# A small float32r matmul pair ahead of the tensor engine's main loop, with the SBUF tensors and semaphores rearranged to hold it

A Trainium2 kernel in raw Bass, reviewed for correctness before it was run.

## The reference

~~~python
import jax, jax.numpy as jnp
from jax import lax
import numpy as np
import math
D_MODEL = 1024
BATCH = 1
SEQ = 1024
DEPTH = 2
N_HEADS = D_MODEL // 128
QK_NOPE_DIM = 64
QK_ROPE_DIM = 32
QK_HEAD_DIM = QK_NOPE_DIM + QK_ROPE_DIM
V_HEAD_DIM = 64
ATTN_WIDTH = N_HEADS * V_HEAD_DIM
Q_LORA_RANK = D_MODEL // 4
KV_LORA_RANK = D_MODEL // 4
ROPE_THETA = 10000.0
Q_BLOCK = 128
FOURIER_WIDTH = D_MODEL // 2
FOURIER_GROUP_DIM = 128
N_FOURIER_GROUPS = FOURIER_WIDTH // FOURIER_GROUP_DIM
N_BRANCHES = 2
NORM_EPS = 1e-6
IN_WIDTH = (Q_LORA_RANK + KV_LORA_RANK + QK_ROPE_DIM + ATTN_WIDTH
            + 2 * FOURIER_WIDTH + N_BRANCHES * D_MODEL)
def _rms_norm(x, g):
    xf = x.astype(jnp.float32)
    y = xf * lax.rsqrt(jnp.mean(xf * xf, axis=-1, keepdims=True) + NORM_EPS)
    return (y * g.astype(jnp.float32)).astype(x.dtype)
def _rope_tables(seq_len, dtype):
    half = QK_ROPE_DIM // 2
    inv_freq = ROPE_THETA ** (-jnp.arange(half, dtype=jnp.float32) / half)
    pos = jnp.arange(seq_len, dtype=jnp.float32)
    ang = pos[:, None] * inv_freq[None, :]
    return jnp.cos(ang).astype(dtype), jnp.sin(ang).astype(dtype)
def _apply_rope(x, cos, sin):
    half = QK_ROPE_DIM // 2
    x1, x2 = x[..., :half], x[..., half:]
    c, s = cos[:, None, :], sin[:, None, :]
    return jnp.concatenate([x1 * c - x2 * s, x2 * c + x1 * s], axis=-1)
def _split_in(p):
    sizes = [Q_LORA_RANK, KV_LORA_RANK, QK_ROPE_DIM, ATTN_WIDTH,
             FOURIER_WIDTH, FOURIER_WIDTH, D_MODEL]
    idx = []
    acc = 0
    for s in sizes:
        acc += s
        idx.append(acc)
    return jnp.split(p, idx, axis=-1)
def _bidirectional_attention(q, k, v):
    b, h, s, dk = q.shape
    nb = s // Q_BLOCK
    scale = QK_HEAD_DIM ** -0.5
    qb = q.reshape(b, h, nb, Q_BLOCK, dk).transpose(2, 0, 1, 3, 4)
    def one_block(q_blk):
        sc = jnp.einsum('bhqd,bhkd->bhqk', q_blk, k).astype(jnp.float32) * scale
        p = jax.nn.softmax(sc, axis=-1)
        return jnp.einsum('bhqk,bhkd->bhqd', p.astype(v.dtype), v)
    o = lax.map(one_block, qb)
    return o.transpose(1, 2, 0, 3, 4).reshape(b, h, s, V_HEAD_DIM)
def _mla_branch(c_q, c_kv, k_pe, q_latent_g, kv_latent_g, w_uq, w_ukv,
                q_head_g, k_head_g, cos, sin):
    b, s, _ = c_q.shape
    q = (_rms_norm(c_q, q_latent_g) @ w_uq).reshape(b, s, N_HEADS, QK_HEAD_DIM)
    kv = (_rms_norm(c_kv, kv_latent_g) @ w_ukv).reshape(b, s, N_HEADS, QK_NOPE_DIM + V_HEAD_DIM)
    k_nope, v = kv[..., :QK_NOPE_DIM], kv[..., QK_NOPE_DIM:]
    k_pe_h = jnp.broadcast_to(k_pe[:, :, None, :], (b, s, N_HEADS, QK_ROPE_DIM))
    k = jnp.concatenate([k_nope, k_pe_h], axis=-1)
    q = _rms_norm(q, q_head_g)
    k = _rms_norm(k, k_head_g)
    q = jnp.concatenate([q[..., :QK_NOPE_DIM], _apply_rope(q[..., QK_NOPE_DIM:], cos, sin)], axis=-1)
    k = jnp.concatenate([k[..., :QK_NOPE_DIM], _apply_rope(k[..., QK_NOPE_DIM:], cos, sin)], axis=-1)
    o = _bidirectional_attention(q.transpose(0, 2, 1, 3), k.transpose(0, 2, 1, 3),
                                 v.transpose(0, 2, 1, 3))
    return o.transpose(0, 2, 1, 3).reshape(b, s, ATTN_WIDTH)
def _fourier_branch(u):
    b, s, _ = u.shape
    ug = u.astype(jnp.float32).reshape(b, s, N_FOURIER_GROUPS, FOURIER_GROUP_DIM)
    f = jnp.real(jnp.fft.fft2(ug, axes=(1, 3), norm='ortho'))
    return f.reshape(b, s, FOURIER_WIDTH).astype(u.dtype)
def first_inputs(seed: int = 0) -> dict:
    key = jax.random.key(seed)
    ks = jax.random.split(key, 14)
    L, D = DEPTH, D_MODEL
    def nrm(k, shape, fan_in):
        return jax.random.normal(k, shape, jnp.float32) * fan_in ** -0.5
    def gain(k, shape):
        return 1.0 + 0.05 * jax.random.normal(k, shape, jnp.float32)
    return {
        "x": jax.random.normal(ks[0], (BATCH, SEQ, D), jnp.float32),
        "norm_g": gain(ks[1], (L, D)),
        "w_in": nrm(ks[2], (L, D, IN_WIDTH), D),
        "q_latent_g": gain(ks[3], (L, Q_LORA_RANK)),
        "kv_latent_g": gain(ks[4], (L, KV_LORA_RANK)),
        "w_uq": nrm(ks[5], (L, Q_LORA_RANK, N_HEADS * QK_HEAD_DIM), Q_LORA_RANK),
        "w_ukv": nrm(ks[6], (L, KV_LORA_RANK, N_HEADS * (QK_NOPE_DIM + V_HEAD_DIM)), KV_LORA_RANK),
        "q_head_g": gain(ks[7], (L, QK_HEAD_DIM)),
        "k_head_g": gain(ks[8], (L, QK_HEAD_DIM)),
        "w_attn_proj": nrm(ks[9], (L, ATTN_WIDTH, D), ATTN_WIDTH),
        "w_fourier_proj": nrm(ks[10], (L, FOURIER_WIDTH, D), FOURIER_WIDTH),
        "b_merge": 0.1 * jax.random.normal(ks[11], (L, N_BRANCHES, D), jnp.float32),
        "w_out": nrm(ks[12], (L, D, D), D) * (2 * DEPTH) ** -0.5,
    }
def first_block(x, norm_g, w_in, q_latent_g, kv_latent_g, w_uq, w_ukv, q_head_g,
              k_head_g, w_attn_proj, w_fourier_proj, b_merge, w_out):
    _, s, _ = x.shape
    cos, sin = _rope_tables(s, x.dtype)
    for l in range(DEPTH):
        h = _rms_norm(x, norm_g[l])
        p = h @ w_in[l]
        c_q, c_kv, k_pe, z_a, u_f, z_f, g_a, g_f = _split_in(p)
        o_a = _mla_branch(c_q, c_kv, k_pe, q_latent_g[l], kv_latent_g[l], w_uq[l], w_ukv[l],
                          q_head_g[l], k_head_g[l], cos, sin)
        y_a = (o_a * jax.nn.silu(z_a)) @ w_attn_proj[l]
        y_f = (_fourier_branch(u_f) * jax.nn.silu(z_f)) @ w_fourier_proj[l]
        m = (jax.nn.sigmoid(g_a + b_merge[l, 0]) * y_a
             + jax.nn.sigmoid(g_f + b_merge[l, 1]) * y_f)
        x = x + m @ w_out[l]
    return x
DEPTH_2 = 1
D_MIX = D_MODEL
ATT_HEADS = 8
ATT_HEAD_DIM = 64
ATT_WIDTH = ATT_HEADS * ATT_HEAD_DIM
KV_LATENT = 128
IDX_HEADS = 8
IDX_DIM = 32
TOPK_MAX = 256
SSM_WIDTH = D_MIX - ATT_WIDTH
GROUP_CH = 16
N_GROUPS = SSM_WIDTH // GROUP_CH
STATE = 64
DT_MIN = 0.001
DT_MAX = 0.1
LN_EPS = 1e-5
RMS_EPS = 1e-6
DEEPNORM_ALPHA = (2 * DEPTH_2) ** 0.25
DEEPNORM_BETA = (8 * DEPTH_2) ** -0.25
SPLITS = (ATT_WIDTH, KV_LATENT, IDX_HEADS * IDX_DIM, IDX_DIM, IDX_HEADS, ATT_WIDTH, SSM_WIDTH, SSM_WIDTH)
D_IN = sum(SPLITS)
def _split_points():
    pts, acc = [], 0
    for s in SPLITS[:-1]:
        acc += s
        pts.append(acc)
    return pts
def layer_norm(x, g, b):
    xf = x.astype(jnp.float32)
    mu = jnp.mean(xf, axis=-1, keepdims=True)
    var = jnp.mean(jnp.square(xf - mu), axis=-1, keepdims=True)
    y = (xf - mu) * lax.rsqrt(var + LN_EPS) * g.astype(jnp.float32) + b.astype(jnp.float32)
    return y.astype(x.dtype)
def rms_norm(x, g):
    xf = x.astype(jnp.float32)
    y = xf * lax.rsqrt(jnp.mean(jnp.square(xf), axis=-1, keepdims=True) + RMS_EPS)
    return y * g.astype(jnp.float32)
def dsa_attention(q, c_kv, q_idx, k_idx, w_idx, kv_g, w_uk, w_uv):
    bsz, seq, _ = q.shape
    n_sel = min(TOPK_MAX, seq // 4)
    n_blk = seq // Q_BLOCK
    c = rms_norm(c_kv, kv_g)
    qh = q.reshape(bsz, seq, ATT_HEADS, ATT_HEAD_DIM)
    q_lat = jnp.einsum('bshd,hcd->bshc', qh, w_uk).astype(jnp.float32) * (ATT_HEAD_DIM ** -0.5)
    qi = q_idx.reshape(bsz, seq, IDX_HEADS, IDX_DIM).astype(jnp.float32) * (IDX_DIM ** -0.5)
    ki = k_idx.astype(jnp.float32)
    wi = w_idx.astype(jnp.float32) * (IDX_HEADS ** -0.5)
    key_pos = jnp.arange(seq, dtype=jnp.int32)
    neg = jnp.finfo(jnp.float32).min
    def to_blocks(a):
        return jnp.moveaxis(a.reshape(bsz, n_blk, Q_BLOCK, *a.shape[2:]), 1, 0)
    def block(args):
        blk, ql_b, qi_b, wi_b = args
        q_pos = blk * Q_BLOCK + jnp.arange(Q_BLOCK, dtype=jnp.int32)
        causal = key_pos[None, :] <= q_pos[:, None]
        idx_logits = jnp.einsum('bthd,bsd->bths', qi_b, ki)
        index_score = jnp.einsum('bths,bth->bts', jax.nn.relu(idx_logits), wi_b)
        index_score = jnp.where(causal[None], index_score, neg)
        _, sel = lax.top_k(index_score, n_sel)
        valid = sel <= q_pos[None, :, None]
        c_sel = jax.vmap(lambda cb, ib: cb[ib])(c, sel)
        s = jnp.einsum('bthc,btkc->bthk', ql_b, c_sel)
        s = jnp.where(valid[:, :, None, :], s, neg)
        p = jax.nn.softmax(s, axis=-1)
        return jnp.einsum('bthk,btkc->bthc', p, c_sel)
    o_lat = lax.map(block, (jnp.arange(n_blk, dtype=jnp.int32), to_blocks(q_lat), to_blocks(qi), to_blocks(wi)))
    o_lat = jnp.moveaxis(o_lat, 0, 1).reshape(bsz, seq, ATT_HEADS, KV_LATENT)
    out = jnp.einsum('bshc,hcd->bshd', o_lat.astype(w_uv.dtype), w_uv)
    return out.reshape(bsz, seq, ATT_WIDTH).astype(q.dtype)
def _ssm_combine(e_i, e_j):
    a_i, b_i = e_i
    a_j, b_j = e_j
    return a_j * a_i, a_j * b_i + b_j
def s5_branch(u, log_dt, a_re, a_im, b_re, b_im, c_re, c_im, d_skip, w_glu, b_glu):
    bsz, seq, _ = u.shape
    f32 = jnp.float32
    u32 = u.astype(f32).reshape(bsz, seq, N_GROUPS, GROUP_CH)
    lam = lax.complex(a_re.astype(f32), a_im.astype(f32))
    dt = jnp.exp(log_dt.astype(f32))[:, None]
    a_bar = jnp.exp(lam * dt)
    b_bar = ((a_bar - 1.0) / lam)[..., None] * lax.complex(b_re.astype(f32), b_im.astype(f32))
    c_mat = lax.complex(c_re.astype(f32), c_im.astype(f32))
    bu = jnp.einsum('bsgc,gpc->bsgp', u32.astype(jnp.complex64), b_bar)
    a_seq = jnp.broadcast_to(a_bar[None, None], (1, seq, N_GROUPS, STATE))
    _, states = lax.associative_scan(_ssm_combine, (a_seq, bu), axis=1)
    y = jnp.einsum('bsgp,gcp->bsgc', states, c_mat).real + d_skip.astype(f32) * u32
    y = jax.nn.gelu(y.reshape(bsz, seq, SSM_WIDTH))
    h = jnp.einsum('bsc,ce->bse', y, w_glu.astype(f32)) + b_glu.astype(f32)
    val, gate = jnp.split(h, 2, axis=-1)
    return (val * jax.nn.sigmoid(gate)).astype(u.dtype)
def hybrid_layer(x, w_in, kv_g, w_uk, w_uv, log_dt, a_re, a_im, b_re, b_im, c_re, c_im, d_skip, w_glu, b_glu, w_out, ln_g, ln_b):
    proj = jnp.einsum('bsd,de->bse', x, w_in)
    q, c_kv, q_idx, k_idx, w_idx, gate_a, u, gate_s = jnp.split(proj, _split_points(), axis=-1)
    att = dsa_attention(q, c_kv, q_idx, k_idx, w_idx, kv_g, w_uk, w_uv)
    ssm = s5_branch(u, log_dt, a_re, a_im, b_re, b_im, c_re, c_im, d_skip, w_glu, b_glu)
    mixed = jnp.concatenate([att * jax.nn.silu(gate_a), ssm * jax.nn.silu(gate_s)], axis=-1)
    y = jnp.einsum('bse,ed->bsd', mixed, w_out)
    return layer_norm(DEEPNORM_ALPHA * x + y, ln_g, ln_b)
def second_inputs(seed: int = 0) -> dict:
    key = jax.random.key(seed)
    ks = jax.random.split(key, 19)
    f = jnp.float32
    L = DEPTH_2
    nrm = jax.random.normal
    x = nrm(ks[0], (BATCH, SEQ, D_MODEL), f)
    w_in = nrm(ks[1], (L, D_MODEL, D_IN), f) * (D_MODEL ** -0.5)
    kv_norm_g = 1.0 + 0.1 * nrm(ks[2], (L, KV_LATENT), f)
    w_uk = nrm(ks[3], (L, ATT_HEADS, KV_LATENT, ATT_HEAD_DIM), f) * (KV_LATENT ** -0.5)
    w_uv = nrm(ks[4], (L, ATT_HEADS, KV_LATENT, ATT_HEAD_DIM), f) * (KV_LATENT ** -0.5) * DEEPNORM_BETA
    log_dt = jax.random.uniform(ks[5], (L, N_GROUPS), f, minval=math.log(DT_MIN), maxval=math.log(DT_MAX))
    n = jnp.arange(STATE, dtype=f)
    a_re = -0.5 + 0.01 * nrm(ks[6], (L, N_GROUPS, STATE), f)
    a_im = jnp.pi * n + 0.01 * nrm(ks[7], (L, N_GROUPS, STATE), f)
    b_re = nrm(ks[8], (L, N_GROUPS, STATE, GROUP_CH), f) * ((2 * GROUP_CH) ** -0.5)
    b_im = nrm(ks[9], (L, N_GROUPS, STATE, GROUP_CH), f) * ((2 * GROUP_CH) ** -0.5)
    c_re = nrm(ks[10], (L, N_GROUPS, GROUP_CH, STATE), f) * ((2 * STATE) ** -0.5)
    c_im = nrm(ks[11], (L, N_GROUPS, GROUP_CH, STATE), f) * ((2 * STATE) ** -0.5)
    d_skip = nrm(ks[12], (L, N_GROUPS, GROUP_CH), f)
    w_glu = nrm(ks[13], (L, SSM_WIDTH, 2 * SSM_WIDTH), f) * (SSM_WIDTH ** -0.5)
    b_glu = 0.01 * nrm(ks[14], (L, 2 * SSM_WIDTH), f)
    w_out = nrm(ks[15], (L, D_MIX, D_MODEL), f) * (D_MIX ** -0.5) * DEEPNORM_BETA
    ln_g = 1.0 + 0.1 * nrm(ks[16], (L, D_MODEL), f)
    ln_b = 0.01 * nrm(ks[17], (L, D_MODEL), f)
    return {'x': x, 'w_in': w_in, 'kv_norm_g': kv_norm_g, 'w_uk': w_uk, 'w_uv': w_uv,
            'log_dt': log_dt, 'a_re': a_re, 'a_im': a_im, 'b_re': b_re, 'b_im': b_im,
            'c_re': c_re, 'c_im': c_im, 'd_skip': d_skip, 'w_glu': w_glu, 'b_glu': b_glu,
            'w_out': w_out, 'ln_g': ln_g, 'ln_b': ln_b}
def second_block(x, w_in, kv_norm_g, w_uk, w_uv, log_dt, a_re, a_im, b_re, b_im, c_re, c_im, d_skip, w_glu, b_glu, w_out, ln_g, ln_b):
    h = x
    for l in range(DEPTH_2):
        h = hybrid_layer(h, w_in[l], kv_norm_g[l], w_uk[l], w_uv[l], log_dt[l], a_re[l], a_im[l],
                         b_re[l], b_im[l], c_re[l], c_im[l], d_skip[l], w_glu[l], b_glu[l],
                         w_out[l], ln_g[l], ln_b[l])
    return h
def setup_inputs(seed=0):
    out = dict(first_inputs(seed))
    for name, value in second_inputs(seed + 1).items():
        if name != "x":
            out[name + "_2"] = value
    return out
def reference(
    x, norm_g, w_in, q_latent_g, kv_latent_g, w_uq, w_ukv, q_head_g, k_head_g, w_attn_proj,
    w_fourier_proj, b_merge, w_out, w_in_2, kv_norm_g_2, w_uk_2, w_uv_2, log_dt_2, a_re_2,
    a_im_2, b_re_2, b_im_2, c_re_2, c_im_2, d_skip_2, w_glu_2, b_glu_2, w_out_2, ln_g_2, ln_b_2,
):
    x = first_block(
        x, norm_g, w_in, q_latent_g, kv_latent_g, w_uq, w_ukv, q_head_g, k_head_g, w_attn_proj,
        w_fourier_proj, b_merge, w_out,
    )
    return second_block(
        x, w_in_2, kv_norm_g_2, w_uk_2, w_uv_2, log_dt_2, a_re_2, a_im_2, b_re_2, b_im_2,
        c_re_2, c_im_2, d_skip_2, w_glu_2, b_glu_2, w_out_2, ln_g_2, ln_b_2,
    )
_drawn_inputs = setup_inputs
def setup_inputs(seed=0):
    import zlib
    import numpy as np
    out = dict(_drawn_inputs(seed))
    spreads = {}
    factors = {'norm_g': 4.479,
     'q_latent_g': 8.0,
     'kv_latent_g': 8.0,
     'w_uq': 3.597,
     'w_ukv': 3.25,
     'q_head_g': 8.0,
     'k_head_g': 8.0,
     'w_attn_proj': 3.245,
     'b_merge': 8.0,
     'kv_norm_g_2': 8.0,
     'w_uk_2': 3.288,
     'w_uv_2': 2.678,
     'log_dt_2': 64.0,
     'a_re_2': 64.0,
     'a_im_2': 64.0,
     'b_re_2': 64.0,
     'b_im_2': 64.0,
     'c_re_2': 64.0,
     'c_im_2': 64.0,
     'b_glu_2': 64.0,
     'ln_b_2': 5.699}
    for name, (base, spread) in spreads.items():
        noise = np.random.default_rng([zlib.crc32(name.encode()), seed]).standard_normal(out[name].shape)
        drawn = base * np.exp(spread * noise) if base else spread * noise
        out[name] = __import__('jax').numpy.asarray(drawn.astype(out[name].dtype))
    for name, factor in factors.items():
        out[name] = (out[name] * factor).astype(out[name].dtype)
    return out
~~~

## The kernel before

This version passed the check below.

Parts that the change does not touch are left out, as marked.

~~~python
from contextlib import ExitStack
import numpy as np
import concourse.bass as bass
from concourse import mybir
ALU = mybir.AluOpType
ACT = mybir.ActivationFunctionType
AX = mybir.AxisListType
F32 = mybir.dt.float32
P = 128
S = 1024
D = 1024
NT = S // P
KD = D // P
L = 2
H = 8
QL = KVL = 256
NOPE, ROPE, VD = 64, 32, 64
QK = NOPE + ROPE
HR = ROPE // 2
AW = H * VD
FW = 512
FG = FW // P
HF = S // 2 + 1
EPS = 1e-6
C_PE, C_ZA, C_U, C_ZF = 512, 544, 1056, 1568
C_GA, C_GF = 2080, 3104
UNITS = H * NT
N_ROWS = KD + 4 + 2 * KD
ROUND = [1 + 2 * NT, 2 * NT, 8, NT, 4 * NT, NT + 1, 9, NT, 8, 8, 8 * KD, 2 * NT]
FIXED = [UNITS // 2, 0, UNITS // 2, 0, UNITS, UNITS, H, 4 * H]
BANK_USES = [sum((n + 7 - b) // 8 for n in ROUND) + FIXED[b] for b in range(8)]
CHUNKS = [(3, "c"), (1, "u"), (2, "up"), (1, "dft"), (1, "za"), (1, "zf")]
CHUNKS += [(4, f"gate{m}") for m in range(KD)] + [(1, "out0"), (1, "out1")]
W_SLOTS = 2
C_COLS = QL + KVL + ROPE
W_DMAS = [sum(n for n, _ in CHUNKS[s::W_SLOTS]) for s in range(W_SLOTS)]
W_TAKES = [sum(n > 0 for n, _ in CHUNKS[s::W_SLOTS]) for s in range(W_SLOTS)]
KVC = 128
IH, ID = 8, 32
TOPK = 256
CH, NG, NST = 16, 32, 64
SW = CH * NG
CL = 8
NC = S // CL
NPAIR = NG // 2
HP = NPAIR // 4
ALPHA = 2 ** 0.25
LN_EPS = 1e-5
MASKED = -3.0e38
TAKEN = -3.4e38
C2_C, C2_GA, C2_U, C2_GS = 512, 936, 1448, 1960
NIDX = C2_GA - C2_C
# ... lines 53 to 77 left out
        self.layer, self.per, self.start = layer, per, self.n
    def leave(self, layers):
        assert self.n - self.start == self.per, (self.n - self.start, self.per)
        self.layer, self.n = None, self.start + layers * self.per
    def done(self, ins):
        ins.then_inc(self.sem, 1)
        self.n += 1
    def wait(self):
        self.eng.wait_ge(self.sem, self.n if self.layer is None else self.layer * self.per + self.n)
    def link(self, ins):
        self.done(ins)
        self.wait()
def build(nc, a, out, dbg=None):
    with ExitStack() as ctx:
        def sb(name, shape, dt=F32):
            return ctx.enter_context(nc.sbuf_tensor(name, shape, dt))
        def sem(name):
            return ctx.enter_context(nc.semaphore(name))
        PS = ctx.enter_context(nc.psum_tensor("PS", [P, 8, 512], F32))
        hT = sb("hT", [P, KD, S])
        R0 = sb("R0", [P, 8, 1024])
        R1 = sb("R1", [P, 8, 1024])
        R2a = sb("R2a", [P, 4, 1024])
        R2b = sb("R2b", [P, 4, 1024])
        R3a = sb("R3a", [P, 4, 1024])
        R3b = sb("R3b", [P, 4, 1024])
        W = sb("W", [P, W_SLOTS, KD * C_COLS])
        ident = sb("ident", [P, P])
        dft_d = sb("dft_d", [P, 2 * P])
        u_mid = sb("u_mid", [P, FG, P])
        cosT = sb("cosT", [P, NT, HR])
        sinT = sb("sinT", [P, NT, HR])
        eps = sb("eps", [P, 1])
        rows = sb("rows", [P, P])
        pT = sb("pT", [P, N_ROWS])
        gq = sb("gq", [P, QK])
        gk = sb("gk", [P, QK])
        ssx = sb("ssx", [P, NT])
        rsx = sb("rsx", [P, NT])
        ssc = sb("ssc", [P, 2 * NT])
        ssh = sb("ssh", [P, 2, NT, H])
        rsh = sb("rsh", [P, 2, NT, H])
        kpe = sb("kpe", [P, NT, ROPE])
        kro = sb("kro", [P, NT, ROPE])
        rt = sb("rt", [P, 4, NT, HR])
        rtp = sb("rtp", [P, 4, NT, HR])
        negm = sb("negm", [P, UNITS])
        rsum = sb("rsum", [P, UNITS])
        rinv = sb("rinv", [P, UNITS])
        mark = sb("mark", [P, 1])
        epsl = sb("epsl", [P, 1])
        x1 = R1
        xn = [R2a[:, t, :] if t < 4 else R2b[:, t - 4, :] for t in range(NT)]
        c_tok = R2a[:, :, :].rearrange("p a b -> p (a b)").rearrange("p (t c) -> p t c", t=NT)
        cT = R2b
        uT = R3a
        fold = R3b[:, :, :].rearrange("p a b -> p (a b)").rearrange("p (g e s) -> p g e s", g=FG, e=2)
        V = R3a[:, :, :].rearrange("p a b -> p (a b)").rearrange("p (j c) -> p j c", j=NT)
        fT = R3b
        odd = R2a[:, 0:2, :].rearrange("p a b -> p (a b)").rearrange("p (g s) -> p g s", g=FG)
        v_mid = R2a[0:1, 2, 0:512]
        r0 = R0[:, :, :].rearrange("p a b -> p (a b)")
        r1 = R1[:, :, :].rearrange("p a b -> p (a b)")
        q_tok = r0[:, 0:NT * H * QK].rearrange("p (t c) -> p t c", t=NT)
        stage = r0[:, NT * H * QK:NT * H * QK + 2 * NT * QK].rearrange("p (s t c) -> p s t c", s=2, t=NT)
        tmp = r0[:, NT * H * QK:NT * H * QK + 1024].rearrange("p (i c) -> p i c", i=2)
        k_tok = r1[:, 0:4096].rearrange("p (t h c) -> p t h c", t=NT, h=H)
        v_tok = r1[:, 4096:8192].rearrange("p (t h c) -> p t h c", t=NT, h=H)
        r2a = R2a[:, :, :].rearrange("p a b -> p (a b)")
        o_tok = r2a.rearrange("p (t c) -> p t c", t=NT)
        Pb = [R2b[:, 0, :], R2b[:, 1, :]]
        PT = [R2b[:, 2, :], R2b[:, 3, :]]
        qT = [R3a[:, 0, :], R3a[:, 1, :]]
        kT = [R3a[:, 2, :], R3a[:, 3, :]]
        oT = R2b
        mT = R0
        sg = R3a[:, :, :].rearrange("p a b -> p (a b)").rearrange("p (i c) -> p i c", c=512)
        def flat(t):
            return t[:, :, :].rearrange("p a b -> p (a b)")
        r3a, r3b, r2b, hTf = flat(R3a), flat(R3b), flat(R2b), flat(hT)
        xT = hT
        sel, at = [], 0
        for t in range(NT):
            w = (t + 1) * P
            half, lo = (r2a, at) if t < 7 else (r2b, 0)
            sel.append(half[:, lo:lo + w])
            at += w
        c2 = r2b[:, 1024:2048].rearrange("p (t c) -> p t c", t=NT)
        c2T = r2b[:, 2048:3072]
        kiz = r0[:, 0:4096].rearrange("p (i s) -> p i s", i=4)
        qiT = r3a[:, 0:2048].rearrange("p (m s) -> p m s", m=2)
        rl = [r3a[:, 2048:3072], r3a[:, 3072:4096]]
        wtok = ssh[:, 0, :, :]
        m8 = ssc[:, 0:8]
        U = r0[:, 0:4096].rearrange("p (j c) -> p j c", j=CL)
        U4 = r0[:, 0:4096].rearrange("p (g j c) -> p g j c", g=NG, j=CL)
        Y = U
        UT = r0[:, 4096:8192].rearrange("p (g c) -> p g c", g=NG)
        yT = r0[:, 4096:8192].rearrange("p (k s) -> p k s", k=4)
        prow = r3b[:, 3328:3712].rearrange("p (i c) -> p i c", i=3)
# ... lines 178 to 182 left out
        CT = flat(u_mid).rearrange("p (i q c) -> p i q c", i=2, q=NPAIR)
        Bb = rt[:, :, :, :].rearrange("p a b c -> p (a b c)").rearrange("p (i q c) -> p i q c", i=2, q=NPAIR)
        Braw = r3b[:, 1728:2240].rearrange("p (i q c) -> p i q c", i=2, q=NPAIR)
        s5c = gk[:, 0:3 * NPAIR].rearrange("p (i q) -> p i q", i=3)
        apow = kpe[:, :, :].rearrange("p a b -> p (a b)").rearrange("p (i q j) -> p i q j", i=2, q=NPAIR)
        def part(t, lo, f, n=1024):
            return t[:, lo + n * (f % 2):lo + n * (f % 2) + n]
        G = [part(r3b, 0, f).rearrange("p (i q j c) -> p i q j c", i=2, q=HP, j=CL) for f in range(2)]
        st_ = [part(r3b, 0, f).rearrange("p (i q c) -> p i q c", i=2, q=HP) for f in range(2)]
        M1 = [part(r3b, 2048, f).rearrange("p (i q c) -> p i q c", i=2, q=HP) for f in range(2)]
        X = M1
        K16 = [part(r3a, 0, f)[0:CH].rearrange("p (g c) -> p g c", g=2 * HP) for f in range(2)]
        rot = [part(r3a, 0, f).rearrange("p (i q c) -> p i q c", i=2, q=HP) for f in range(2)]
        TT = [part(r3a, 2048, f).rearrange("p (g c) -> p g c", g=2 * HP) for f in range(2)]
        ca_re = [part(r2b, 3072, f, 512).rearrange("p (q i c) -> p q i c", q=HP, i=CL) for f in range(2)]
        ca_ni = [x.rearrange("p (q i c) -> p q i c", q=HP, i=CL) for x in
                 (r2a[:, 3584:4096], rtp[:, :, :, :].rearrange("p a b c -> p (a b c)"))]
        mix = R1
        DT = rinv[0:CH, 0:NG]
        dtmp = kro[0:CH, 0:2 * HP, 0:CH]
        vb = [r3b[:, 0:512], r3b[:, 512:1024]]
        gb = [r3b[:, 1024:1536], r3b[:, 1536:2048]]
        kvg = sinT[:, :, :].rearrange("p a b -> p (a b)")
        qT2 = R3a
        wuk = r3b[:, 2048:2560]
        wukT = CT.rearrange("p i q c -> p (i q c)").rearrange("p (m c) -> p m c", m=4)
        wuv = Bb.rearrange("p i q c -> p (i q c)").rearrange("p (h d) -> p h d", h=H)
        qlT = R0
        Pb2 = [r3b[:, 0:1024], r3b[:, 1024:2048]]
        xt = [r3b[:, 2048:3072], r3b[:, 3072:4096]]
        lng, lnb = r3a[:, 0:1024], r3a[:, 1024:2048]
        att = [r3a[:, 2048:2560], r3a[:, 2560:3072]]
        olT = [r3a[:, 3072:3584], r3a[:, 3584:4096]]
        PT2 = [hTf[:, i * 4096:(i + 1) * 4096].rearrange("p (k c) -> p k c", k=NT) for i in range(2)]
        tri = dft_d[:, 0:P]
        ki4 = r3b[:, 2304:2304 + KD * 4 * ID].rearrange("p (k c) -> p k c", k=KD)
        xres = nc.dram_tensor("xres", (S, D), F32, kind="Internal").ap()
        full = [sem(f"bank_full{b}") for b in range(8)]
        free = [sem(f"bank_free{b}") for b in range(8)]
        w_in_slot = [sem(f"w_loaded{s}") for s in range(W_SLOTS)]
        w_used = [sem(f"w_used{s}") for s in range(W_SLOTS)]
        s_const = sem("constants_loaded")
        s_xin = sem("x_loaded")
        s_par = sem("parameters_loaded")
        s_xsave = sem("x_saved")
        s_xback = sem("x_reloaded")
        s_init = sem("memsets_done")
        s_std = sem("x_std_ready")
        s_xn = sem("x_normed")
        s_hT = sem("hT_ready")
        s_pT = sem("parameters_turned")
        s_c = sem("c_evacuated")
        s_cstd = sem("c_std_ready")
        s_cn = sem("c_normed")
        s_cT = sem("cT_ready")
        s_kpe = sem("kpe_evacuated")
        s_uT = sem("uT_ready")
        s_fold = sem("folded")
        s_V = sem("spectrum_ready")
        s_fT = sem("fT_ready")
        s_sq = sem("head_squares_ready")
        s_ss = sem("head_sums_ready")
        s_q = sem("q_evacuated")
        s_ssall = sem("all_head_sums_ready")
        s_hstd = sem("head_std_ready")
        s_hrs = sem("head_rstd_ready")
        s_stage = sem("qk_staged")
        s_qkT = sem("qkT_ready")
        s_nm = sem("neg_max_ready")
        s_o = sem("head_output_ready")
        s_oT = sem("oT_ready")
        s_silu = sem("silu_ready")
        s_sm = sem("silu_multiplied")
        s_sig = sem("sigmoid_ready")
        s_sigused = sem("sigmoid_used")
        s_mT = sem("mT_ready")
        s_xnew = sem("x_new_ready")
        s2_par = sem("second_parameters_loaded")
        s2_rows = sem("second_rows_loaded")
        s2_ld = sem("log_dt_spread")
        s2_ki = sem("indexer_key_weights_repeated")
        s2_kz = sem("indexer_key_zeros_ready")
        s2_c = sem("second_latent_normed")
        s2_relu = sem("index_relu_ready")
        s2_acc = sem("index_relu_added")
        s2_sel = sem("selection_ready")
        s2_prep = sem("s5_parameters_ready")
        s2_G = sem("s5_input_powers_ready")
        s2_CA = sem("s5_output_powers_ready")
        s2_K = sem("s5_kernel_ready")
        s2_TT = [sem(f"s5_toeplitz_loaded{i}") for i in range(2)]
        s2_TT0 = sem("s5_toeplitz_zeroed")
        s2_R = sem("s5_rotations_ready")
        s2_w = sem("s5_states_turned_back")
        s2_z = sem("s5_scanned")
        s2_X = sem("s5_states_ready")
        s2_glu = sem("glu_ready")
        s2_wk = sem("wuk_loaded")
        s2_wv = sem("wuv_loaded")
        s2_ln = sem("ln_parameters_loaded")
        s2_nm = sem("masked_scores_ready")
        s2_xt = [sem(f"x_tile_loaded{i}") for i in range(2)]
        s2_r = sem("centred_ready")
        s2_sq = sem("ln_std_ready")
        s2_o = sem("out_tile_ready")
        s2_od = [sem(f"out_tile_written{i}") for i in range(2)]
        s_dve = sem("dve_steps")
        s_act = sem("act_steps")
        s_pool = sem("pool_steps")
        s_out = sem("output_written")
        marks = {}
        block = ctx.enter_context(nc.Block())
        @block.tensor
        def _(pe):
            bk = Banks(full, free)
            pe.wait_ge(s_const, 64)
            pe.wait_ge(s_init, 3)
            def begin(b):
                pe.wait_ge(free[b], bk.take(b))
                return PS[:, b, :]
            def weights(l, i):
                s = i % W_SLOTS
                pe.wait_ge(w_in_slot[s], 16 * (l * W_DMAS[s] + sum(n for n, _ in CHUNKS[s:i + 1:W_SLOTS])))
                return W[:, s, :]
            def k_of(slot):
                return slot[:, 0:4096].rearrange("p (k c) -> p k c", k=8)
            with pe.Fori(0, L) as l:
                bk.enter(l)
                pe.wait_ge(s_par, 96 * l + 96)
                b0 = begin(0)
                pe.transpose(b0[:, 0:P], rows[:, :], ident[:, :]).then_inc(full[0], 1)
                hT_free = []
                for t in range(NT):
                    pe.wait_ge(s_xn, l * NT + t + 1)
                    for j in range(2):
                        b = (1 + 2 * t + j) % 8
                        o = begin(b)
                        for k in range(4):
                            f = 4 * j + k
                            mm = pe.transpose(o[:, k * P:(k + 1) * P], xn[t][:, f * P:(f + 1) * P], ident[:, :])
                        mm.then_inc(full[b], 1)
                    hT_free.append((b, bk.count(b)))
                wc = weights(l, 0).rearrange("p (k c) -> p k c", k=8)
                for t in range(NT):
                    pe.wait_ge(free[hT_free[t][0]], hT_free[t][1])
                    b = (2 * t) % 8
                    for lo, hi, o in ((0, QL + ROPE, begin(b)), (QL + ROPE, C_COLS, begin(b + 1))):
                        for k in range(KD):
                            mm = pe.matmul(o[:, 0:hi - lo], hT[:, k, t * P:(t + 1) * P], wc[:, k, lo:hi],
                                           start=(k == 0), stop=(k == 7))
                        mm.then_inc(full[b + (lo > 0)], 1)
                wu = k_of(weights(l, 1))
                for m in range(4):
                    for n in range(2):
                        b = 2 * m + n
                        o = begin(b)
                        for k in range(KD):
                            mm = pe.matmul(o, wu[:, k, m * P:(m + 1) * P], hT[:, k, n * 512:(n + 1) * 512],
                                           start=(k == 0), stop=(k == 7))
                            if m == n == k == 0:
                                mm.then_inc(w_used[0], 1)
                        mm.then_inc(full[b], 1)
                for t in range(NT):
                    pe.wait_ge(s_cn, l * NT + t + 1)
                    o = begin(t % 8)
                    for k in range(4):
                        mm = pe.transpose(o[:, k * P:(k + 1) * P], c_tok[:, t, k * P:(k + 1) * P], ident[:, :])
# ... lines 350 to 370 left out
                for j in range(NT):
                    o = begin(j % 8)
                    e, s0 = j // 4, (j % 4) * P
                    for g in range(FG):
                        og = o[:, g * P:(g + 1) * P]
                        mm = pe.matmul(og, fold[:, g, e, s0:s0 + P], dft_d[:, e * P:(e + 1) * P],
                                       start=True, stop=True)
                        if j == g == 0:
                            mm.then_inc(w_used[0], 1)
                    mm.then_inc(full[j % 8], 1)
                o = begin(0)
                for g in range(FG):
                    mm = pe.matmul(o[0:1, g * P:(g + 1) * P], u_mid[:, g, 0:1], dft_d[:, 0:P], start=True, stop=True)
                mm.then_inc(full[0], 1)
                pe.wait_ge(free[7], bk.count(7))
                pe.wait_ge(free[0], bk.count(0))
                wd = weights(l, 3)[:, 0:KD * HF].rearrange("p (k c) -> p k c", k=8)
                for g in range(FG):
                    gs = slice(g * P, (g + 1) * P)
                    o = begin(g)
                    for j in range(4):
                        pe.matmul(o, V[:, j, gs], wd[:, j, 0:512], start=(j == 0), stop=False)
                    pe.matmul(o, v_mid[:, gs], wd[0:1, 4, 0:512], start=False, stop=True).then_inc(full[g], 1)
                    o = begin(4 + g)
                    for j in range(4, 8):
# ... lines 396 to 398 left out
                for g in range(FG):
                    gs = slice(g * P, (g + 1) * P)
                    for j in range(4):
                        pe.matmul(o[:, g:g + 1], V[:, j, gs], wd[:, j, 512:HF], start=(j == 0), stop=False)
                    mm = pe.matmul(o[:, g:g + 1], v_mid[:, gs], wd[0:1, 4, 512:HF], start=False, stop=True)
                mm.then_inc(full[0], 1)
                def qk_turn(h, i):
# ... lines 406 to 413 left out
                def scores(u):
# ... lines 415 to 421 left out
                    for n in range(2):
                        mm = pe.matmul(PS[:, b + n, :], qT[h % 2][0:QK, t * P:(t + 1) * P],
                                       kT[h % 2][0:QK, n * 512:(n + 1) * 512], start=True, stop=True)
                    mm.then_inc(full[b], 1)
                def p_turn(u):
# ... lines 427 to 434 left out
                def pv(u):
# ... lines 436 to 440 left out
                    for k in range(NT):
                        mm = pe.matmul(PS[:, 6, t * VD:(t + 1) * VD], PT[u % 2][:, k * P:(k + 1) * P],
                                       v_tok[:, k, h, :], start=(k == 0), stop=(k == 7))
                    if t == NT - 1:
# ... lines 445 to 477 left out
                for m in range(KD):
                    g = weights(l, 6 + m)[:, 0:24 * P].rearrange("p (k c) -> p k c", c=P)
                    first = True
                    for n in range(2):
                        for br in range(4):
# ... lines 483 to 512 left out
            for t in range(NT):
                for j in range(2):
                    b = (2 * t + j) % 8
                    o = begin(b)
                    for k in range(4):
                        f = 4 * j + k
                        mm = pe.transpose(o[:, k * P:(k + 1) * P], x1[:, t, f * P:(f + 1) * P], ident[:, :])
                    mm.then_inc(full[b], 1)
            x_done = [bk.count(b) for b in range(8)]
# ... lines 522 to 571 left out
            def s5_kernel(f):
# ... lines 573 to 581 left out
                for i in range(2):
                    o = begin(2 + i)
                    for k in range(HP):
                        q, r_ = k, slice(NST * i, NST * i + NST)
                        qq = f * HP + q
                        for (lo, hi, cr, ci) in ((0, CH, CT[r_, 0, qq, :], CT[r_, 1, qq, :]),
                                                 (CH, P, ca_re[p][r_, q, 0:CL - 1, :], ca_ni[p][r_, q, 0:CL - 1, :])):
                            oo = o[0:CH, k * P + lo:k * P + hi]
                            pe.matmul(oo, Bb[r_, 0, qq, :], cr, start=True, stop=False)
                            mm = pe.matmul(oo, Bb[r_, 1, qq, :], ci, start=False, stop=True)
                    mm.then_inc(full[2 + i], 1)
                marks["kernel", f] = bk.count(3)
            def s5_states(f):
                p = f % 2
                pe.wait_ge(free[1], m1_free[f])
                for i in range(2):
                    o = begin(4 + i)
                    for q in range(HP):
                        for hh in range(2):
                            mm = pe.matmul(o[hh * NST:(hh + 1) * NST, q * NC:(q + 1) * NC],
                                           M1[p][:, i, q, hh * NST:(hh + 1) * NST], UT[:, 2 * (f * HP + q) + hh, :],
                                           start=True, stop=True)
                    mm.then_inc(full[4 + i], 1)
                marks["states", f] = bk.count(5)
            def s5_outputs(f):
# ... lines 607 to 609 left out
                for i in range(2):
                    o = begin(6 + i)
                    for k in range(HP):
                        g = 2 * k + i
                        q, r_ = k, slice(NST * i, NST * i + NST)
                        og = o[:, k * P:(k + 1) * P]
                        pe.matmul(og, UT[:, 2 * HP * f + g, :], TT[p][:, g, :], start=True, stop=False)
                        pe.matmul(og, X[p][r_, 0, q, :], ca_re[p][r_, q, :, :], start=False, stop=False)
                        mm = pe.matmul(og, X[p][r_, 1, q, :], ca_ni[p][r_, q, :, :], start=False, stop=True)
                    mm.then_inc(full[6 + i], 1)
                marks["y", f] = bk.count(7)
            for b in range(8):
                pe.wait_ge(free[b], bk.count(b))
            for v in range((NT - 2) * IH):
# ... lines 624 to 627 left out
                for n in range((w + 511) // 512):
                    mm = pe.matmul(PS[:, b + n, 0:min(512, w - 512 * n)],
                                   qiT[:, h // 4, t * P:(t + 1) * P],
                                   kiz[:, h % 4, n * 512:min(w, n * 512 + 512)], start=True, stop=True)
                    if n == 0 and w > 512 and v == 2 * IH:
                        mm.then_inc(w_used[0], 1)
# ... lines 634 to 706 left out
            for h in range(H):
                for n in range(2):
# ... lines 709 to 711 left out
                    pe.matmul(o, wukT[r_, h // 2, :], qT2[r_, h // 2, n * 512:(n + 1) * 512],
                              start=True, stop=True).then_inc(full[b], 1)
            marks["qlat"] = bk.count(0)
            marks["attention"] = list(bk.n)
# ... lines 716 to 718 left out
            def scores2(u):
# ... lines 720 to 723 left out
                for n in range((w + 511) // 512):
                    mm = pe.matmul(PS[:, b + n, 0:min(512, w - 512 * n)], qlT[:, h, t * P:(t + 1) * P],
                                   c2T[:, n * 512:min(w, n * 512 + 512)], start=True, stop=True)
                mm.then_inc(full[b], 1)
            def p_turn2(u):
# ... lines 729 to 747 left out
            def att_out(t):
                o = begin(7)
                pe.wait_ge(free[6], ol_free[1])
                for h in range(H):
                    mm = pe.matmul(o[:, h * VD:(h + 1) * VD], olT[h // 4][:, (h % 4) * P:(h % 4 + 1) * P], wuv[:, h, :],
                                   start=True, stop=True)
                mm.then_inc(full[7], 1)
            def att_turn(t):
# ... lines 756 to 761 left out
            def out_half(t, n, half):
# ... lines 763 to 766 left out
                wo = k_of(weights2(6 + n)) if t == half == 0 else k_of(W[:, n, :])
                o = begin(6 + n) if half == 0 else PS[:, 6 + n, :]
                for k in range(4 * half, 4 * half + 4):
                    mm = pe.matmul(o, mix[:, k, t * P:(t + 1) * P], wo[:, k, :], start=(k == 0), stop=(k == 7))
# ... lines 771 to 796 left out
        def _(sp):
            sp.dma_start(x1[:, :, :], a["x"][0].rearrange("(t p) d -> p t d", p=P)).then_inc(s_xin, 16)
            sp.dma_start(ident[:, :], a["c_ident"]).then_inc(s_const, 16)
            sp.dma_start(dft_d[:, :], a["c_dft_d"]).then_inc(s_const, 16)
# ... lines 801 to 846 left out
            with sp.Fori(0, L) as l:
# ... lines 848 to 855 left out
                chunk(l, 1)
                sp.dma_start(xres.rearrange("(t p) d -> p t d", p=P), x1[:, :, :]).then_inc(s_xsave, 16)
                for i in range(2, 6):
                    chunk(l, i)
                sp.wait_ge(s_o, l + 1)
                sp.wait_ge(s_xsave, l * 16 + 16)
                sp.dma_start(x1[:, :, :], xres.rearrange("(t p) d -> p t d", p=P)).then_inc(s_xback, 16)
                for i in range(6, len(CHUNKS)):
                    chunk(l, i)
# ... lines 865 to 891 left out
            for i, n in enumerate(["c_re_2", "c_im_2"]):
                for hh in range(2):
                    small(craw[:, 4 * i:4 * i + 4, hh * NST:(hh + 1) * NST],
                          a[n][0].rearrange("g c p -> (g c) p").rearrange("(k r) p -> r k p", r=P), s2_par)
            for i, n in enumerate(["b_re_2", "b_im_2"]):
                small(Braw[:, i], a[n][0].rearrange("(q h) p c -> (h p) q c", h=2), s2_par)
            load2(1, cols(C2_U, SW))
            small(xres.rearrange("(t p) d -> p t d", p=P), x1[:, :, :], s_xsave)
            load2(2, cols(C2_GA, AW))
            for f in range(4):
                if f == 2:
                    load2(3, cols(C2_GS, SW))
                if f >= 2:
                    sp.wait_ge(full[7], marks["y", f - 2])
                sp.wait_ge(s2_K, f + 1)
                for j in range(CL):
                    sp.dma_start(TT[f % 2][j * CH:(j + 1) * CH, :, j * CH:P], K16[f % 2][:, :, 0:(CL - j) * CH]
                                 ).then_inc(s2_TT[f % 2], 16)
            load2(4, lambda slot: [(slot.rearrange("p (k c) -> p k c", k=4),
                                    a["w_glu_2"][0].rearrange("(k p) c -> p k c", p=P))])
            load2(5, cols(0, AW))
            sp.wait_ge(full[7], marks["y", 3])
            small(wuk.rearrange("p (h d) -> p h d", h=H), a["w_uk_2"][0].rearrange("h c d -> c h d"), s2_wk)
            small(wuv, a["w_uv_2"][0].rearrange("h c d -> c h d"), s2_wv)
            for n in range(2):
                load2(6 + n, lambda slot, n=n: [(slot.rearrange("p (k c) -> p k c", k=KD),
                      a["w_out_2"][0, :, n * 512:(n + 1) * 512].rearrange("(k p) c -> p k c", p=P))])
            sp.wait_ge(full[0], marks["qlat"])
            small(lng, a["ln_g_2"][0].partition_broadcast(P), s2_ln)
            small(lnb, a["ln_b_2"][0].partition_broadcast(P), s2_ln)
            sp.wait_ge(s_xsave, 16 * (L + 1))
            for t in range(NT):
                if t >= 2:
                    sp.wait_ge(s2_od[t % 2], 16 * (t // 2))
                small(xt[t % 2], xres[t * P:(t + 1) * P, :], s2_xt[t % 2])
                if t >= 1:
                    sp.wait_ge(s2_o, t)
                    small(out[0, (t - 1) * P:t * P, :], xt[(t - 1) % 2], s2_od[(t - 1) % 2])
            sp.wait_ge(s2_o, NT)
            small(out[0, (NT - 1) * P:, :], xt[(NT - 1) % 2], s2_od[(NT - 1) % 2])
            for i in range(2):
                sp.wait_ge(s2_od[i], 16 * (NT // 2))
        @block.scalar
        def _(act):
            bk = Banks(full, free)
            st = Steps(act, s_act)
            PER = NT + 2 * NT
            act.wait_ge(s_init, 3)
            act.wait_ge(s_xin, 16)
            def arrive(b):
                act.wait_ge(full[b], bk.take(b) + 1)
                return PS[:, b, :]
            with act.Fori(0, L) as l:
                bk.enter(l)
                st.enter(l, PER)
                act.wait_ge(s_xnew, l + 1)
                for t in range(NT):
                    st.link(act.activation(xn[t], x1[:, t, :], ACT.Square, accum_out=ssx[:, t:t + 1]))
                    act.activation(ssx[:, t:t + 1], ssx[:, t:t + 1], ACT.Sqrt, bias=eps[:, :], scale=1.0 / D
                                   ).then_inc(s_std, 1)
                bk.skip(ROUND[0])
                for t in range(NT):
                    b = (2 * t) % 8
                    for j in range(2):
                        o = arrive(b + j)
                        st.done(act.activation(cT[:, j, 0:256], o[:, 0:256], ACT.Square,
                                               accum_out=ssc[:, 2 * t + j:2 * t + j + 1]))
                        act.activation(c_tok[:, t, j * 256:(j + 1) * 256], o[:, 0:256], ACT.Copy)
                        if j == 0:
                            act.activation(kpe[:, t, :], o[:, QL:QL + ROPE], ACT.Copy).then_inc(free[b], 1)
                    st.wait()
                    act.activation(ssc[:, 2 * t:2 * t + 2], ssc[:, 2 * t:2 * t + 2], ACT.Sqrt, bias=eps[:, :],
                                   scale=1.0 / QL).then_inc(free[b + 1], 1)
                for b in range(8):
                    o = arrive(b)
                    act.activation(uT[:, b // 2, (b % 2) * 512:(b % 2 + 1) * 512], o, ACT.Copy).then_inc(free[b], 1)
                bk.skip(ROUND[3])
                for t in range(NT):
                    for j in range(4):
                        i = 4 * t + j
                        b = i % 8
                        o = arrive(b)
                        n_before = l * 4 * NT + i - 1
                        if i >= 2:
                            act.wait_ge(s_ss, n_before)
                        if j < 2:
                            act.activation(q_tok[:, t, j * 4 * QK:(j + 1) * 4 * QK], o[:, 0:4 * QK], ACT.Copy)
                            act.activation(tmp[:, i % 2, 0:4 * QK], o[:, 0:4 * QK], ACT.Square).then_inc(free[b], 1)
                        else:
                            act.activation(tmp[:, i % 2, 0:4 * NOPE].rearrange("p (h c) -> p h c", h=4),
                                           o.rearrange("p (h c) -> p h c", h=4)[:, :, 0:NOPE], ACT.Square
                                           ).then_inc(s_sq, 1)
                for j in range(NT):
                    o = arrive(j)
                    act.activation(V[:, j, :], o, ACT.Copy).then_inc(free[j], 1)
                act.wait_ge(s_ssall, l + 1)
                act.activation(rsh[:, :, :, :], ssh[:, :, :, :], ACT.Sqrt, bias=eps[:, :], scale=1.0 / QK
                               ).then_inc(s_hstd, 1)
                o = arrive(0)
# ... lines 991 to 1004 left out
                for u in range(UNITS + 1):
# ... lines 1006 to 1009 left out
                    if u < UNITS:
                        b = 2 * (u % 2)
                        bk.take(b)
                        act.wait_ge(s_nm, l * UNITS + u + 1)
                        act.activation(Pb[u % 2], PS[:, b:b + 2, :].rearrange("p a c -> p (a c)"), ACT.Exp,
                                       bias=negm[:, u:u + 1], accum_out=rsum[:, u:u + 1]).then_inc(free[b], 1)
                    if 1 <= u % NT <= 4 and u // NT + 1 < H:
# ... lines 1017 to 1044 left out
            def flat_bank(b, lo, hi):
                return PS[:, b:b + 2, :].rearrange("p a c -> p (a c)")[:, lo:hi]
            for t in range(NT):
                b = (2 * t) % 8
# ... lines 1049 to 1164 left out
            def ln_std(t):
                act.wait_ge(s2_r, t + 1)
                st.link(act.activation(r2b[:, 3072:4096], xt[t % 2], ACT.Square, accum_out=rsx[:, t:t + 1]))
                act.activation(rsx[:, t:t + 1], rsx[:, t:t + 1], ACT.Sqrt, bias=epsl[:, :], scale=1.0 / D
                               ).then_inc(s2_sq, 1)
            for u in range(H * NT):
# ... lines 1171 to 1208 left out
        def _(dve):
            bk = Banks(full, free)
            st = Steps(dve, s_dve)
            PER = 1 + NT + NT + 4 + 2 * NT + 9 + H
# ... lines 1213 to 1220 left out
            def arrive(b):
                dve.wait_ge(full[b], bk.take(b) + 1)
                return PS[:, b, :]
            with dve.Fori(0, L) as l:
                bk.enter(l)
# ... lines 1226 to 1231 left out
                def norm(t):
                    dve.wait_ge(s_std, l * NT + t + 1)
                    st.link(dve.reciprocal(rsx[:, t:t + 1], ssx[:, t:t + 1]))
                    dve.tensor_scalar(xn[t], x1[:, t, :], rsx[:, t:t + 1], None, ALU.mult).then_inc(s_xn, 1)
                norm(0)
                for t in range(NT):
# ... lines 1238 to 1325 left out
                for u in range(UNITS + 1):
                    if u < UNITS:
                        b = 2 * (u % 2)
                        arrive(b)
                        if u % NT == NT - 1:
                            sums_ready.append(bk.count(b))
                        dve.tensor_reduce(negm[:, u:u + 1], PS[:, b:b + 2, :].rearrange("p a c -> p (a c)"), AX.X,
                                          ALU.max, negate=True).then_inc(s_nm, 1)
                    if u >= 1:
                        o = arrive(4)
# ... lines 1336 to 1340 left out
                dve.wait_ge(free[6], bk.count(6))
                dve.memset(mark[:, :], 0.0).then_inc(s_o, 1)
                bk.skip(ROUND[7])
                for b in range(8):
# ... lines 1345 to 1365 left out
                for n in range(2):
                    for t in range(NT):
                        o = arrive(t)
                        xx = x1[:, t, n * 512:(n + 1) * 512]
                        dve.tensor_tensor(xx, xx, o, ALU.add).then_inc(free[t], 1)
                for b in range(8):
                    dve.wait_ge(free[b], bk.count(b))
                dve.memset(mark[:, :], 0.0).then_inc(s_xnew, 1)
            bk.leave(L)
            st.leave(L)
            dve.memset(epsl[:, :], LN_EPS).then_inc(s_init, 1)
            dve.wait_ge(s2_rows, 16 * 7)
            dve.tensor_copy(prow[0:NPAIR, 0, :].rearrange("q (h p) -> q h p", h=2),
# ... lines 1379 to 1408 left out
            ROUNDER = 1.5 * 2.0 ** 23
            def exp(dst, src):
# ... lines 1411 to 1421 left out
                ts(p, p, 1.0, None, ALU.add)
                ki = v("eki").bitcast(mybir.dt.int32)
                ts(ki, k, 127.0, 8388608.0, ALU.add, ALU.mult)
                tt(dst, p, v("eki"), ALU.mult)
            def sincos(sn, cs, z):
# ... lines 1427 to 1467 left out
                tt(cs, x2, m, ALU.mult)
            dt_, zr, zi = v("dt"), v("zr"), v("zi")
            exp(dt_, lam[:, 0, :])
            tt(zr, lam[:, 1, :], dt_, ALU.mult)
# ... lines 1472 to 1628 left out
            for u in range(H * NT):
# ... lines 1630 to 1635 left out
                if u >= 2:
                    bp = 2 * (u % 2)
                    dve.wait_ge(full[4 + (((u - 2) // H) >= 4)], bk.count(4 + (((u - 2) // H) >= 4)))
                dve.tensor_tensor_reduce(Pb2[u % 2][:, 0:w], PS[:, b:b + 2, :].rearrange("p a c -> p (a c)")[:, 0:w],
                                         sel[t], -1.0, 3.4e38, ALU.add, ALU.min, negm[:, u:u + 1]).then_inc(s2_nm, 1)
                if u >= 1:
# ... lines 1642 to 1668 left out
        def _(pool):
# ... lines 1670 to 1765 left out
            def rotations(f):
                p = f % 2
                pool.wait_ge(s2_TT[f % 2], 16 * CL * (f // 2 + 1))
                R = rot[p]
# ... lines 1770 to 1803 left out
            def rotate(f):
                p = f % 2
                R = rot[p]
# ... lines 1807 to 1875 left out
def kernel(**inputs):
# ... lines 1877 to 1880 left out
    for name, v in {**inputs, **tables()}.items():
        v = np.ascontiguousarray(v)
        arrays[f"in_{name}"] = v
        a[name] = nc.dram_tensor(f"in_{name}", v.shape, mybir.dt.from_np(v.dtype), kind="ExternalInput").ap()
    out = nc.dram_tensor("out_0", (1, S, D), F32, kind="ExternalOutput").ap()
# ... lines 1886 to 1889 left out
~~~

## The change

The version runs a float32r matmul in the two-block kernel without touching its arithmetic. The scalar engine rounds four columns of x into a new float32r tensor `frt`, and the tensor engine multiplies it by itself twice into a corner of PSUM bank 0 before the layer loop. A semaphore `s_frt` carries both handovers. To keep the SBUF and semaphore budgets level, `mark` and `epsl` become two columns of one tensor `me`, and `s_c` gives its place to `s_frt`.

~~~diff
--- before.py
+++ after.py
@@ -123,10 +123,11 @@
         rtp = sb("rtp", [P, 4, NT, HR])
         negm = sb("negm", [P, UNITS])
         rsum = sb("rsum", [P, UNITS])
         rinv = sb("rinv", [P, UNITS])
-        mark = sb("mark", [P, 1])
-        epsl = sb("epsl", [P, 1])
+        frt = sb("frt", [P, 4], mybir.dt.float32r)
+        me = sb("me", [P, 2])
+        mark, epsl = me[:, 0:1], me[:, 1:2]
         x1 = R1
         xn = [R2a[:, t, :] if t < 4 else R2b[:, t - 4, :] for t in range(NT)]
         c_tok = R2a[:, :, :].rearrange("p a b -> p (a b)").rearrange("p (t c) -> p t c", t=NT)
         cT = R2b
@@ -230,9 +231,9 @@
         s_std = sem("x_std_ready")
         s_xn = sem("x_normed")
         s_hT = sem("hT_ready")
         s_pT = sem("parameters_turned")
-        s_c = sem("c_evacuated")
+        s_frt = sem("frt")
         s_cstd = sem("c_std_ready")
         s_cn = sem("c_normed")
         s_cT = sem("cT_ready")
         s_kpe = sem("kpe_evacuated")
@@ -296,8 +297,12 @@
         def _(pe):
             bk = Banks(full, free)
             pe.wait_ge(s_const, 64)
             pe.wait_ge(s_init, 3)
+            pe.wait_ge(s_frt, 1)
+            pe.matmul(PS[0:4, 0, 0:4], frt[:, :], frt[:, :], start=True, stop=True)
+            pe.matmul(PS[0:4, 0, 0:4], frt[:, :], frt[:, :], start=True, stop=True).then_inc(s_frt, 1)
+            pe.wait_ge(s_frt, 2)
             def begin(b):
                 pe.wait_ge(free[b], bk.take(b))
                 return PS[:, b, :]
             def weights(l, i):
@@ -937,8 +942,9 @@
             st = Steps(act, s_act)
             PER = NT + 2 * NT
             act.wait_ge(s_init, 3)
             act.wait_ge(s_xin, 16)
+            act.activation(frt[:, :], x1[:, 0, 0:4], ACT.Copy).then_inc(s_frt, 1)
             def arrive(b):
                 act.wait_ge(full[b], bk.take(b) + 1)
                 return PS[:, b, :]
             with act.Fori(0, L) as l:
~~~

## The check

The check is the build for the chip, then a run in the instruction-level simulator with its race detector on. The run must end, and the outputs must be finite and agree with the reference within bounds. The ways it can end:

A. it passes
B. a data race: two accesses to the same memory (SBUF, PSUM or DRAM) that nothing orders, a PSUM bank conflict among them
C. a semaphore race: a wait that different increments can meet, or an increment or clear that is not ordered with a wait and can change what the wait sees
D. deadlock or hang: instructions wait on each other for ever, whether the build finds the cycle, the simulator stops, or the run times out
E. NaN or inf turns up in an output or on the way
F. wrong values: finite, but they differ from the reference by more than the check allows
G. a read of memory that was never written or still holds another tile's data, or an access out of bounds
H. the build refuses the kernel: no space, an operand or instruction that the hardware rules do not allow, or a check of the builder such as low-precision accumulation
I. the chip stops the program with an error

## The review, before the run

**PSUM bank 0.** The new writes go to `PS[0:4, 0, 0:4]`. The next writer is `b0 = begin(0)` with the parameter transpose, on the same engine and behind `pe.wait_ge(s_frt, 2)`. That wait is met only when the second matmul has completed.
- No other engine touches bank 0 before `full[0]` rises, and the new matmuls raise neither `full` nor `free`. All `Banks` counts therefore stay as they were.
- Nobody reads the 4x4 result. The next user of those columns is a transpose that overwrites them, so no stale accumulation follows.

**The two matmuls against each other.** Both write the same 16 words with `start=True, stop=True` and no wait between them. The Trainium skill's page "TensorE: Matmul & The Clock Gate" says matmuls start and finish in program order. The kernel's K loops already write one region back to back without waits. This is safe unless the detector treats a restarted group differently from an accumulating one.

**`frt`.** Its one writer is `act.activation(frt[:, :], x1[:, 0, 0:4], ACT.Copy).then_inc(s_frt, 1)`, which covers all 128 partitions and 4 columns. Its one reader is PE, behind `pe.wait_ge(s_frt, 1)`. It is never rewritten, so there is no reuse hazard and no unwritten read.

**The read of `x1`.** It follows `act.wait_ge(s_xin, 16)`, and the load adds exactly 16. Later writers of R1 are `k_tok`/`v_tok`, the `xback` reload, the residual add and the second block's `mix`. All of them depend on PE work that comes after PE's wait on `s_frt`, so the read is ordered before them. The `xres` save only reads.

**`s_frt` counts.** It receives one increment from ACT and one from PE, both outside `Fori`. PE's increment comes after its own wait for 1, so only ACT can meet that wait. The wait for 2 needs both. There is no clear and no trip dependence.

**Deadlock.** ACT needs `s_init` at 3 and the x load. The x load is the first SP instruction, and PE already waited for the same `s_init`. Nothing in that chain waits on PE.

**Removal of `s_c`.** A leftover use would be a name error. The ACT loop that evacuates c is shown whole. It increments `free[b]`, `free[b + 1]` and the step semaphore, never `s_c`. A waiter in the hidden lines would already have hung the passing version, unless another engine raised it.

**`mark` and `epsl` in `me`.** Both are `[P, 1]` fp32 columns at element offsets 0 and 1, with disjoint bytes. Uses such as `mark[:, :]` and `bias=epsl[:, :]` work on a slice, as `negm[:, u:u + 1]` already does as a bias. Concurrent access to neighbouring columns already happens in `ssx`, so a byte-accurate detector stays quiet.

**SBUF space.**
- The seven large buffers take 163840 bytes per partition and `W` takes 34816. The small tensors came to 14076, for a total of 212732.
- The Trainium skill's page "SBUF — State Buffer" leaves 224 − 16 KiB, about 208 KiB.
- Two 4-byte tensors become one of 16 and one of 8, giving 212748 unpadded. With 32- or 64-byte padding the footprint is unchanged.
- At 64 bytes it is exactly full before and after, which explains the merge.

**float32r rules.** This is the place that deserves the least trust, since no other matmul here uses the type.
- Both operands are float32r, with K=128, M=4 and N=4. The innermost counts are even and of unit step, the output starts at partition 0, and the destination is fp32.
- The operand is produced by an instruction whose output type is float32r, so it is rounded on write rather than viewed through a cast of unrounded fp32.
- The remaining risk is a builder rule on this type that the code does not reveal.

**Numerics.** The x values are finite and the product is discarded. No existing operand changes type, and no output path changes.

Chances: A 0.80, B 0.05, C 0.01, D 0.02, E 0.01, F 0.01, G 0.01, H 0.08, I 0.01.
Forecast: A

## The result

The version passed the check.

## An earlier try

An earlier version of this change failed with a data race:

~~~text
RaceCondition: Single-core race (core 0)
WRITE(mark) without proper synchronization with prior op WRITE(mark) which is DVE instruction #747, but this WRITE is only synchronized with DVE instructions through #746.
Prior Instruction I-10110 : DVE Memset wait:S[bank_free7]>=R[DVE_tmp_10084] out=[dt.float32@mark_set:[[1, 128], [1, 1]]] mode=Const constant=0  update:S[x_new_ready]++1
Current Instruction I-10113 : DVE Memset out=[dt.float32@mark_set:[[1, 128], [1, 1]]] mode=Const constant=925353388  update:S[memsets_done]++1
~~~

From that version to this one:

~~~diff
--- before.py
+++ after.py
@@ -118,22 +118,21 @@
         ssh = sb("ssh", [P, 2, NT, H])
         rsh = sb("rsh", [P, 2, NT, H])
         kpe = sb("kpe", [P, NT, ROPE])
         kro = sb("kro", [P, NT, ROPE])
         rt = sb("rt", [P, 4, NT, HR])
         rtp = sb("rtp", [P, 4, NT, HR])
         negm = sb("negm", [P, UNITS])
         rsum = sb("rsum", [P, UNITS])
         rinv = sb("rinv", [P, UNITS])
-        frt = sb("frt", [P, 8], mybir.dt.float32r)
-        mark = sb("mark", [P, 1])
-        epsl = mark
-        epsl = mark
+        frt = sb("frt", [P, 4], mybir.dt.float32r)
+        me = sb("me", [P, 2])
+        mark, epsl = me[:, 0:1], me[:, 1:2]
         x1 = R1
         xn = [R2a[:, t, :] if t < 4 else R2b[:, t - 4, :] for t in range(NT)]
         c_tok = R2a[:, :, :].rearrange("p a b -> p (a b)").rearrange("p (t c) -> p t c", t=NT)
         cT = R2b
         uT = R3a
         fold = R3b[:, :, :].rearrange("p a b -> p (a b)").rearrange("p (g e s) -> p g e s", g=FG, e=2)
         V = R3a[:, :, :].rearrange("p a b -> p (a b)").rearrange("p (j c) -> p j c", j=NT)
         fT = R3b
         odd = R2a[:, 0:2, :].rearrange("p a b -> p (a b)").rearrange("p (g s) -> p g s", g=FG)
@@ -294,20 +293,20 @@
         s_out = sem("output_written")
         marks = {}
         block = ctx.enter_context(nc.Block())
         @block.tensor
         def _(pe):
             bk = Banks(full, free)
             pe.wait_ge(s_const, 64)
             pe.wait_ge(s_init, 3)
             pe.wait_ge(s_frt, 1)
-            pe.matmul(PS[0:8, 0, 0:8], frt[:, :], frt[:, :], start=True, stop=True)
-            pe.matmul(PS[0:8, 0, 0:8], frt[:, :], frt[:, :], start=True, stop=True).then_inc(s_frt, 1)
+            pe.matmul(PS[0:4, 0, 0:4], frt[:, :], frt[:, :], start=True, stop=True)
+            pe.matmul(PS[0:4, 0, 0:4], frt[:, :], frt[:, :], start=True, stop=True).then_inc(s_frt, 1)
             pe.wait_ge(s_frt, 2)
             def begin(b):
                 pe.wait_ge(free[b], bk.take(b))
                 return PS[:, b, :]
             def weights(l, i):
                 s = i % W_SLOTS
                 pe.wait_ge(w_in_slot[s], 16 * (l * W_DMAS[s] + sum(n for n, _ in CHUNKS[s:i + 1:W_SLOTS])))
                 return W[:, s, :]
             def k_of(slot):
@@ -938,19 +937,19 @@
             for i in range(2):
                 sp.wait_ge(s2_od[i], 16 * (NT // 2))
         @block.scalar
         def _(act):
             bk = Banks(full, free)
             st = Steps(act, s_act)
             PER = NT + 2 * NT
             act.wait_ge(s_init, 3)
             act.wait_ge(s_xin, 16)
-            act.activation(frt[:, :], x1[:, 0, 0:8], ACT.Copy).then_inc(s_frt, 1)
+            act.activation(frt[:, :], x1[:, 0, 0:4], ACT.Copy).then_inc(s_frt, 1)
             def arrive(b):
                 act.wait_ge(full[b], bk.take(b) + 1)
                 return PS[:, b, :]
             with act.Fori(0, L) as l:
                 bk.enter(l)
                 st.enter(l, PER)
                 act.wait_ge(s_xnew, l + 1)
                 for t in range(NT):
                     st.link(act.activation(xn[t], x1[:, t, :], ACT.Square, accum_out=ssx[:, t:t + 1]))
~~~

## Which parts matter

Each of these was run through the same check:

- the change without its part at lines 300 to 300 (from `def begin(b):`) of the kernel before: passed the check
- the change without its part at lines 941 to 941 (from `def arrive(b):`) of the kernel before: deadlocked ("DeadlockException: Deadlock detected! / simulate(): machine quiescent with 15 timeline(s) still parked — deadlock: /   core 0 I-12016: parked on SemWait { wait: SyncWait { sync_type: semaphore, id: 144, ant_name: Some("head_rstd_ready"), wait_mode: sem_ge_reg, wait_value: None, wait_reg: Some("Pool_tmp_12013") }, receive_overhead_ns: 35 }")

## Why

The added work is closed on itself, and the orderings on `frt`, `s_frt` and bank 0 are visible in shown lines. Some later writers of R1, such as those of `k_tok` and `v_tok`, stand in lines left out.

**The `mark` and `epsl` columns.** At the end of each trip of the layer loop, DVE runs `dve.memset(mark[:, :], 0.0).then_inc(s_xnew, 1)`, and after the loop `dve.memset(epsl[:, :], LN_EPS).then_inc(s_init, 1)`. In the source, only the loop's end, `bk.leave(L)` and `st.leave(L)` stand between them. The body of `Steps.leave` is shown and has no wait. That of `Banks.leave` is left out, but the message of the earlier try shows that no wait there covers the first memset. What keeps the pair legal is `mark, epsl = me[:, 0:1], me[:, 1:2]`, which gives them disjoint bytes of one tensor.

The earlier try had `epsl = mark`. The detector refused it: the second write "is only synchronized with DVE instructions through #746", while the first was #747. The two semaphores updated in the message, `x_new_ready` and `memsets_done`, match these two memsets. The constant 925353388 is the bit pattern of 1e-5, which is `LN_EPS`. Being on one engine did not order the two writes for this check. Two columns of one tensor passed; one shared column is the race.

**`frt`.** ACT writes it once, in `act.activation(frt[:, :], x1[:, 0, 0:4], ACT.Copy).then_inc(s_frt, 1)`. PE reads it only after `pe.wait_ge(s_frt, 1)`. The read of `x1` follows `act.wait_ge(s_xin, 16)`.

**`s_frt` counts.** The first increment can come only from ACT, because PE's increment sits on the second matmul, after PE's own wait for 1. `pe.wait_ge(s_frt, 2)` needs both. All of it stands outside `Fori`, so no trip count enters.

The run without the ACT part shows how much hangs on that one increment. In code order, PE's wait for 1 stands before its loop, and before every transpose and every increment of a `full` semaphore. The only instruction that could satisfy the wait was the removed one. PE therefore stops there, and ACT can get no further in the loop than its first `o = arrive(b + j)`. The printed message names a Pool timeline parked on `head_rstd_ready`. That is a consequence further down the chain; PE's own entry is not in the text shown.

**PSUM bank 0.** The pair writes `PS[0:4, 0, 0:4]` before any `begin`. It touches neither `full` nor `free`, so the bank counts are unchanged. The next user, `b0 = begin(0)`, is on the same engine and behind the wait for 2, and nothing reads the small product. The run without the PE part also passed, so no output depends on it.

**What is not settled.**
- The passing version shows that the build accepts a float32r matmul of this shape and that the detector accepts the back-to-back pair. It does not test the product's value, which is discarded.
- The earlier try also had 8 columns in `frt` and 8x8 matmuls. The reported race concerns only `mark`. Eight columns with separate `mark` and `epsl` were not run.
- Whether SBUF space forced the merge is open. `frt` beside the two old tensors was not run, and the allocator's padding is not shown.
- Whether `pe.wait_ge(s_frt, 2)` is needed is open. A version without only that line was not run.

## On a chip

No run on a chip is shown. A simulator pass leaves open how a float32r matmul behaves on silicon, and because the code discards the product, a wrong value there would not reach the output. The Trainium skill's page "TensorE: Matmul & The Clock Gate" supports matmul program order, which covers the two writes to one region of bank 0.

## The review in hindsight

The forecast was right. Two steps decided it. One was the count on `s_frt`: "PE's increment comes after its own wait for 1, so only ACT can meet that wait." The run without the ACT part bears this out, since PE then has no one to release it.

The other was the paragraph on `me`: "Both are `[P, 1]` fp32 columns at element offsets 0 and 1, with disjoint bytes." The earlier try shows that this is the fact that matters. The review did not go on to set the two memsets side by side. The loop's last `mark` memset and the `epsl` memset have no wait between them that covers the first, as the earlier try's message shows, so disjointness is their only protection. The two memsets and the body of `Steps.leave` are printed; the body of `Banks.leave` is not.

One statement is stronger than the evidence. "At 64 bytes it is exactly full before and after, which explains the merge" rests on a padding that nothing shown states. The ordering of the `x1` read was argued from PE's wait on `s_frt`, which holds. The run without the PE part passed with no one waiting on that semaphore, so for this check it is not the only ordering: DVE also waits on `s_std`, which ACT raises after that read.

The place of least trust, the float32r rules, proved harmless in the build.

## What to carry to other kernels

When a change saves space by merging small scratch tensors, list every write and read of each old name, on every engine, and look for a wait between neighbours. Two DVE writes to the same bytes with no wait on the first between them failed the race check here, while the same writes to adjacent columns passed. When a change adds a wait at the head of an engine's stream, find its one setter first: with that setter removed, this kernel deadlocked, and the entry printed named a different engine and a different semaphore.
